# A change to a kernel

A Trainium2 kernel in Tile. Each change is traced through the code before it is run; then its result is given, and at the end why.

## The inputs

From the reference program:

~~~python
D_MODEL = 1024
BATCH = 1
SEQ = 1024
DEPTH = 2
PLE_DIM = 256
ROPE_THETA = 500000.0
MAX_POS_OFFSET = 4096
A_HEAD_DIM = 64
A_HEADS = D_MODEL // (2 * A_HEAD_DIM)
A_ROT = A_HEAD_DIM // 4
A_PATTERNS = ((128, 1), (512, 4), (2048, 16))
B_HEADS = D_MODEL // 128
B_Q_LORA = 3 * D_MODEL // 8
B_KV_LORA = D_MODEL // 4
B_NOPE = 64
B_ROPE = 32
B_V = 64
C_HEAD_DIM = 64
C_HEADS = D_MODEL // (2 * C_HEAD_DIM)
C_ROT = C_HEAD_DIM // 4
D_FF = 256 * math.ceil(8 * D_MODEL / 3 / 256)
CONV_WIDTH = 3
Q_BLOCK = 128
LN_EPS = 1e-5
RMS_EPS = 1e-6
NEG_INF = -1e30
N_AB = (DEPTH + 1) // 2
N_C = DEPTH // 2
ALPHA = (2 * DEPTH) ** 0.25
BETA = (8 * DEPTH) ** -0.25
A_WIDTH = A_HEADS * A_HEAD_DIM
AB_IN = 3 * A_WIDTH + B_Q_LORA + B_KV_LORA + B_ROPE
AB_MIX = A_WIDTH + B_HEADS * B_V
C_QK = C_HEADS * 2 * C_HEAD_DIM
C_MIX = C_HEADS * 2 * C_HEAD_DIM
kernel_name = "hybrid_dilated_mla_diff_encoder"
~~~

The reference program's inputs, by name, type and shape:

~~~text
x: float32 [1, 1024, 1024]
p: float32 [2, 1, 1024, 256]
positions: int32 [1, 1024]
ab_w_in: float32 [1, 1024, 2208]
ab_q_norm: float32 [1, 384]
ab_w_q_up: float32 [1, 384, 768]
ab_kv_norm: float32 [1, 256]
ab_w_kv_up: float32 [1, 256, 1024]
ab_w_out: float32 [1, 1024, 1024]
c_w_qkv: float32 [1, 1024, 3072]
c_lambda: float32 [1, 4, 64]
c_subln: float32 [1, 128]
c_w_out: float32 [1, 1024, 1024]
ln_mix_g: float32 [2, 1024]
ln_mix_b: float32 [2, 1024]
ffn_w_gate: float32 [2, 1024, 2816]
ffn_w_up: float32 [2, 1024, 2816]
ffn_conv_w: float32 [2, 3, 2816]
ffn_conv_b: float32 [2, 2816]
ffn_w_down: float32 [2, 2816, 1024]
ln_ffn_g: float32 [2, 1024]
ln_ffn_b: float32 [2, 1024]
ple_w_gate: float32 [2, 1024, 1024]
ple_w_proj: float32 [2, 256, 1024]
~~~

## The kernel

This version passes the check below. Parts that the changes do not touch are left out, as marked.

~~~python
import math
from contextlib import ExitStack
import concourse.bass as bass
import concourse.tile as tile
from concourse import bass_utils, mybir
from concourse._compat import with_exitstack
F32 = mybir.dt.float32
F32R = mybir.dt.float32r
I32 = mybir.dt.int32
AF = mybir.ActivationFunctionType
ALU = mybir.AluOpType
AX = mybir.AxisListType
P = 128
NT = 8
NK = 8
NF = 22
ALPHA = 4.0 ** 0.25
LN_EPS = 1e-5
RMS_EPS = 1e-6
B_SCALE = 96.0 ** -0.5
LAM_INIT = 0.8 - 0.6 * math.exp(-0.3)
N_UNITS = 36
PE_SLOTS = ((15, 5, 0), (6, 1, 0))
MT_SLOT = (0, 0)
GRP = 2
@with_exitstack
def tile_hybrid_encoder(
# ... lines 28 to 50 left out
    ln_fb: bass.AP,
    w_gate: bass.AP,
    w_up: bass.AP,
    conv: bass.AP,
    w_down: bass.AP,
    w_ple: bass.AP,
    w_pp: bass.AP,
    out: bass.AP,
):
    nc = tc.nc
    cp = ctx.enter_context(tc.tile_pool(name="cp", bufs=1))
    sm = ctx.enter_context(tc.tile_pool(name="sm", bufs=6))
    up = ctx.enter_context(tc.tile_pool(name="up", bufs=N_UNITS))
    ps = ctx.enter_context(tc.tile_pool(name="ps", bufs=2, space=bass.MemoryType.PSUM))
    dr = ctx.enter_context(tc.tile_pool(name="dr", bufs=1, space=bass.MemoryType.DRAM))
    count = [0]
    def nm(s):
        count[0] += 1
        return f"{s}_{count[0]}"
    def unit(s, shape, dt=F32):
        return up.tile(shape, dt, tag="u", name=nm(s))
    def runit(s, shape):
        return unit(s, shape, F32R)
    class Region:
        def __init__(self, kb):
            self.cm = tc.tile_pool(name=nm("rg"), bufs=8 if kb == 3 else 6)
            self.pool = self.cm.__enter__()
        def tile(self, s, shape, dt=F32R):
            return self.pool.tile(shape, dt, tag="r", name=nm(s))
        def raw(self, s, shape):
            return self.pool.tile(shape, F32, tag="raw", name=nm(s), bufs=2)
        def close(self):
            self.cm.__exit__(None, None, None)
    region = [None]
    def new_region(kb):
        if region[0] is not None:
            region[0].close()
        region[0] = Region(kb)
    def rtile(s, shape, dt=F32R):
        return region[0].tile(s, shape, dt)
    def small(s, shape, dt=F32, bufs=6):
        return sm.tile(shape, dt, tag=s, name=nm(s), bufs=bufs)
    def mid1(s, shape, dt=F32, tag="nat"):
        return sm.tile(shape, dt, tag=tag, name=nm(s), bufs=3 if tag == "nat" else 2)
    def mid2(s, shape, dt=F32):
        return sm.tile(shape, dt, tag="mid2", name=nm(s), bufs=4)
    def big(s, shape, dt=F32):
        return sm.tile(shape, dt, tag="big", name=nm(s), bufs=1)
    def bank(s):
        return ps.tile([P, 512], F32, tag="b", name=nm(s), bufs=4)
    def banks2(s):
        return ps.tile([P, 1024], F32, tag="s", name=nm(s), bufs=2)
    def f32(ap):
        return ap.bitcast(F32)
    def blocks(ap):
        return ap.rearrange("p (k q) -> p k q", q=P)
    def tk(t):
        return slice((t % 4) * P, (t % 4) * P + P)
    def pool_copy(o, i):
        nc.gpsimd.tensor_scalar(o, i, 1.0, 1.0, op0=ALU.mult, op1=ALU.mult)
    def lo_part(lo, src, hi):
        nc.vector.tensor_tensor(lo, src, f32(hi), op=ALU.subtract)
    def split(raw, h, l, hi=None, lo=None):
        if hi is nc.scalar:
            nc.scalar.copy(h, raw)
        else:
            pool_copy(h, raw)
        (lo or nc.vector).tensor_tensor(l, raw, f32(h), op=ALU.subtract)
    def load_split(dram, shape, s, make=runit, hi=None, lo=None):
        r = region[0].raw(s + "r", shape)
        nc.sync.dma_start(out=r, in_=dram)
        h, l = make(s + "h", shape), make(s + "l", shape)
        split(r, h, l, hi, lo)
        return h, l
    def mm3(o, lh, ll, rh, rl, start, stop):
        nc.tensor.matmul(o, lhsT=lh, rhs=rh, start=start, stop=False)
        nc.tensor.matmul(o, lhsT=lh, rhs=rl, start=False, stop=False)
        nc.tensor.matmul(o, lhsT=ll, rhs=rh, start=False, stop=stop)
    def transpose(o, i):
        nc.tensor.transpose(o, in_=i, identity=ident)
    ident = cp.tile([P, P], F32, name="ident")
    nc.sync.dma_start(out=ident, in_=ident_in)
    ones = cp.tile([P, P], F32, name="ones")
    nc.vector.memset(ones, 1.0)
    mhalf = cp.tile([P, 1], F32, name="mhalf")
    nc.vector.memset(mhalf, -0.5)
    eps_ln = cp.tile([P, 1], F32, name="eps_ln")
    nc.vector.memset(eps_ln, LN_EPS)
    C2a = cp.tile([P, NT, 16], F32, name="C2a")
    S2a = cp.tile([P, NT, 16], F32, name="S2a")
    C2b = cp.tile([P, NT, 32], F32, name="C2b")
    S2b = cp.tile([P, NT, 32], F32, name="S2b")
    def rope_tables():
        shp = [P, NT, 24]
        post = cp.tile([P, NT], I32, name="post")
        nc.sync.dma_start(out=post, in_=pos)
        posf = cp.tile([P, NT], F32, name="posf")
        nc.vector.tensor_copy(posf, post)
        iv = cp.tile([P, 24], F32, name="iv")
# ... lines 150 to 157 left out
        c2 = 1.9350051879882812e-3
# ... lines 159 to 174 left out
        for half in range(2):
# ... lines 176 to 180 left out
        nc.vector.tensor_copy(S2b[:, :, 16:32], sn[:, :, 8:24])
    def rope(src, dst, c2, s2, n, half):
        shp = [P, n, 2 * half]
        t1 = small("rope1", shp, bufs=2)
        t2 = small("rope2", shp, bufs=2)
        cb = c2.unsqueeze(1).to_broadcast(shp)
        sb = s2.unsqueeze(1).to_broadcast(shp)
        eng = nc.gpsimd
        eng.tensor_tensor(t1, src, cb, op=ALU.mult)
        eng.tensor_tensor(t2[:, :, 0:half], src[:, :, half:2 * half], sb[:, :, 0:half], op=ALU.mult)
        eng.tensor_tensor(t2[:, :, half:2 * half], src[:, :, 0:half], sb[:, :, half:2 * half], op=ALU.mult)
        if len(dst.shape) == 4:
            shp = [P, n, dst.shape[2], 2 * half]
            eng.tensor_tensor(dst, t1.unsqueeze(2).to_broadcast(shp), t2.unsqueeze(2).to_broadcast(shp), op=ALU.add)
        else:
            eng.tensor_tensor(dst, t1, t2, op=ALU.add)
    convt = cp.tile([P, 2, NF, 4], F32, name="convt")
    gain = cp.tile([P, 5], F32, name="gain")
    sub = cp.tile([P, 1], F32, name="sub")
    lam2 = cp.tile([P, 2], F32, name="lam2")
    neglam = cp.tile([P, 1], F32, name="neglam")
    def constants():
        nc.sync.dma_start(out=convt, in_=conv)
        nc.sync.dma_start(out=gain, in_=gain_b)
        nc.sync.dma_start(out=sub, in_=subln)
        nc.vector.tensor_scalar(sub, sub, 1.0 - LAM_INIT, None, op0=ALU.mult)
        lamt = mid1("lamt", [P, 4, 64])
        nc.sync.dma_start(out=lamt, in_=lam_in.partition_broadcast(P))
        for i in range(2):
            nc.vector.tensor_tensor(lamt[:, 2 * i, :], lamt[:, 2 * i, :], lamt[:, 2 * i + 1, :], op=ALU.mult)
            nc.vector.tensor_reduce(out=lam2[:, i:i + 1], in_=lamt[:, 2 * i, :], axis=AX.X, op=ALU.add)
        nc.scalar.activation(lam2, lam2, AF.Exp)
        nc.vector.tensor_tensor(neglam, lam2[:, 1:2], lam2[:, 0:1], op=ALU.subtract)
        nc.vector.tensor_scalar(neglam, neglam, LAM_INIT, None, op0=ALU.subtract)
    mix = [dr.tile([NK, P, 1024], F32, name=f"mix{i}") for i in range(2)]
    pes = [dr.tile([NT, P, 1024], F32, name=f"pes{i}") for i in range(2)]
    xres = dr.tile([NT, P, 1024], F32, name="xres")
    def transposed(xn, put):
        for b in range(2):
            pt = blocks(bank("xt"))
            for j in range(4):
                k = 4 * b + j
                transpose(pt[:, j, :], xn[:, k * P:(k + 1) * P])
            put(b, pt)
    class XTok:
        def __init__(self):
            self.h, self.l, self.raw = [None] * NT, [None] * NT, {}
        def put(self, t, xn):
            self.h[t] = runit("xth", [P, NK, P])
            self.l[t] = runit("xtl", [P, NK, P])
            def put(b, pt):
                h, l = self.h[t][:, 4 * b:4 * b + 4, :], self.l[t][:, 4 * b:4 * b + 4, :]
                nc.scalar.copy(h, pt)
                lo_part(l, pt, h)
            transposed(xn, put)
        def begin(self, t, blk):
            raw = unit("x0r", [P, NK, P])
            self.h[t], self.l[t] = runit("xth", [P, NK, P]), runit("xtl", [P, NK, P])
            blk.w = []
            for i in range(4):
                ks = slice(2 * i, 2 * i + 2)
                nc.sync.dma_start(out=raw[:, ks], in_=xT_in[t, :, ks])
                blk.load_part(i, True)
                nc.scalar.copy(self.h[t][:, ks], raw[:, ks])
                lo_part(self.l[t][:, ks], raw[:, ks], self.h[t][:, ks])
        def load(self, t):
            self.raw[t] = unit("x0r", [P, NK, P])
            nc.sync.dma_start(out=self.raw[t], in_=xT_in[t])
        def split(self, t):
            self.h[t], self.l[t] = runit("xth", [P, NK, P]), runit("xtl", [P, NK, P])
            raw = self.raw.pop(t)
            nc.scalar.copy(self.h[t], raw)
            lo_part(self.l[t], raw, self.h[t])
        def tok(self, k, t):
            return self.h[t][:, k, :], self.l[t][:, k, :]
    class XHalf:
        def __init__(self):
            self.h, self.l = [None] * 2, [None] * 2
        def put(self, t, xn):
            hf = t // 4
            if t % 4 == 0:
                self.h[hf] = [runit("xhh", [P, 2, 512]) for _ in range(4)]
                self.l[hf] = [runit("xhl", [P, 2, 512]) for _ in range(4)]
            def put(b, pt):
                for j in range(2):
                    h = self.h[hf][2 * b + j][:, :, tk(t)]
                    l = self.l[hf][2 * b + j][:, :, tk(t)]
                    nc.scalar.copy(h, pt[:, 2 * j:2 * j + 2, :])
                    lo_part(l, pt[:, 2 * j:2 * j + 2, :], h)
            transposed(xn, put)
        def half(self, k, hf):
            return self.h[hf][k // 2][:, k % 2, :], self.l[hf][k // 2][:, k % 2, :]
    class PT:
        def __init__(self):
            self.h = [runit("pth", [P, 4, 256]) for _ in range(2)]
            self.l = [runit("ptl", [P, 4, 256]) for _ in range(2)]
        def put(self, t, pr):
            sl = slice((t % 2) * P, (t % 2) * P + P)
            def put(b, pt):
                nc.scalar.copy(self.h[b][:, :, sl], pt)
                lo_part(self.l[b][:, :, sl], pt, self.h[b][:, :, sl])
            transposed(pr, put)
        def terms(self):
            return [(k, self.h[k // 4][:, k % 4, :], self.l[k // 4][:, k % 4, :]) for k in range(NK)]
    class PTA:
        def __init__(self, t):
            self.hf, self.base = t // 4, (t % 4) // 2
            self.h = [runit("pth", [P, 4, 256]), runit("pth", [P, 3, 256])]
            self.l = [runit("ptl", [P, 4, 256]), runit("ptl", [P, 3, 256])]
            b, sl = (2, slice(0, P)) if self.base == 0 else (0, slice(P, 256))
            for x in (self.h[1], self.l[1]):
                nc.gpsimd.tensor_scalar(x[:, b, sl], ident, 0.0, 1.0, op0=ALU.mult, op1=ALU.mult)
        def put(self, t, e):
            sl = slice((t % 2) * P, (t % 2) * P + P)
            lo, n = other_tiles(t)
            for x, first, blk, m in ((0, 0, 0, 4), (1, 4, lo - self.base, n)):
                pt = blocks(bank("xt"))
                for j in range(m):
                    transpose(pt[:, j, :], e[:, (first + j) * P:(first + j + 1) * P])
                h, l = self.h[x][:, blk:blk + m, sl], self.l[x][:, blk:blk + m, sl]
                nc.scalar.copy(h, pt[:, 0:m, :])
                lo_part(l, pt[:, 0:m, :], h)
        def terms(self):
            return ([(4 * self.hf + k, self.h[0][:, k, :], self.l[0][:, k, :]) for k in range(4)]
                    + [(4 * (1 - self.hf) + self.base + k, self.h[1][:, k, :], self.l[1][:, k, :]) for k in range(3)])
    def other_tiles(t):
        lo, hi = max(t % 4 - 1, 0), min(t % 4 + 1, 3)
        return lo, hi - lo + 1
    def exp_rows(dst, s, negmax, l):
        nc.scalar.activation(dst, s, AF.Exp, bias=negmax, scale=1.0, accum_out=l)
    def av_pair(vat, odd, pt, oT, q4):
        po = bank("av")[:, 0:256]
        terms = pt.terms()
# ... lines 314 to 320 left out
    class Plan:
        def __init__(self):
            self.at = {}
        def add(self, slot, place, *steps):
            self.at.setdefault((slot, place), []).extend(steps)
        def spread(self, steps, first, last):
            n = last - first + 1
            for j, step in enumerate(steps):
                self.add(first + j * n // len(steps), "mid", step)
        def run(self, slot, place):
            for step in self.at.get((slot, place), ()):
                step()
    def pipeline(items, plan):
        n = len(items)
        items[0].prep()
# ... lines 336 to 356 left out
    class Block64:
        def __init__(self, xt, wdram, is_a):
            self.xt, self.wdram, self.is_a = xt, wdram, is_a
            self.ks, self.v, self.q = [None] * 2, [None] * 2, None
            self.nat = {}
            self.qt = {}
        def load(self, idle=False):
            self.w = []
            for i in range(4):
                self.load_part(i, idle or self.is_a)
        def load_part(self, i, idle):
            if idle:
                hi, lo = nc.gpsimd if i % 2 else nc.scalar, nc.vector
            else:
                hi, lo = nc.gpsimd, nc.gpsimd if i else nc.vector
            self.w.append(load_split(self.wdram[:, 2 * i:2 * i + 2, :], [P, 2, 384], "w", rtile, hi, lo))
        def plan(self, plan, slot, per):
            if slot > 0:
                plan.add(slot - 1, "mid", self.load)
            for t in range(0 if slot > 0 else 1, NT):
                plan.add(slot + per * t, "last" if t == 0 else "mid", lambda t=t: self.project(t))
            plan.add(*((slot + per * (NT - 1), "last") if per == 1 else (slot + per * (NT - 1) + 1, "mid")), lambda: self.keys(NT - 1))
# ... lines 379 to 406 left out
        def keys(self, t):
            nat = self.nat.pop(t)
            pt = bank("kt")[:, 0:P]
            transpose(pt, nat[:, 2:4, :].rearrange("p j d -> p (j d)"))
            for j in range(2):
                h, l = (slice(0, 64), slice(64, 128)) if j == 0 else (slice(64, 128), slice(0, 64))
                ks = self.ks[t // 4][:, j, tk(t)]
                nc.scalar.copy(ks[h], pt[h])
                lo_part(ks[l], pt[h], ks[h])
# ... lines 416 to 426 left out
        def scores(self, qt, i, j):
            s = banks2("s")
            for kh in range(2):
                for hl in range(2):
                    nc.tensor.matmul(s[:, kh * 512:kh * 512 + 512], lhsT=qt[:, hl, i, :], rhs=self.ks[kh][:, j, :],
                                     start=hl == 0, stop=hl == 1)
            return s
    class ItemA:
        def __init__(self, blk, j, t, mask, st):
            self.blk, self.j, self.t, self.mask, self.st = blk, j, t, mask, st
        def prep(self):
            self.qt = self.blk.query(self.t, [self.j])
# ... lines 439 to 460 left out
        def b(self):
            if self.t % 2 == 0:
                self.st["pt"] = self.make_pt()
            self.st["pt"].put(self.t, self.e)
            self.pt = self.st["pt"]
        def make_pt(self):
            return PTA(self.t)
        def c(self):
            if self.j == 0 and self.t == 1:
                self.st["oT"] = unit("oT", [P, 1024])
            oT = self.st["oT"]
            av_pair(lambda k: self.blk.v[k // 4][:, k % 4, self.j * P:(self.j + 1) * P], self.j == 1, self.pt, oT,
                    self.t // 2)
            if self.j == 1 and self.t == NT - 1:
                self.st["sink"](oT)
    class BlockB:
        def __init__(self, cT, group, pair):
            self.cT, self.g, self.pr = cT, group, pair
            self.k = [None] * 2
            self.v = [None] * 2
            self.nat = {}
        def steps(self):
            out = []
            if self.pr % 2 == 0:
                out += [self.g.load] + [lambda t=t: self.g.project(t) for t in range(NT)]
            out.append(self.load)
            out += [lambda t=t: self.project(t) for t in range(NT)]
            return out
        def load(self):
            self.w = self.cT.gain_split(w_kvup[self.pr], [P, 2, 256], 3, "wk")
        def project(self, t):
# ... lines 492 to 512 left out
        def keys(self, t):
            nat = self.nat.pop(t)
            pt = blocks(bank("kt"))
            for j in range(2):
                transpose(pt[0:96, j, :], nat[:, j, :])
            h, l = (x[:, :, tk(t)] for x in self.k[t // 4])
            nc.scalar.copy(h, pt[0:96, 0:2, :])
            lo_part(l, pt[0:96, 0:2, :], h)
    class GroupB:
        def __init__(self, cT, g):
            self.cT, self.g = cT, g
            self.q = [None] * 4
        def load(self):
            self.w = (self.cT.gain_split(w_qup[self.g, :, 0:2, :], [P, 2, 384], 0, "wq")
                      + self.cT.gain_split(w_qup[self.g, :, 2:3, :], [P, 1, 384], 2, "wq"))
# ... lines 528 to 538 left out
    class ItemB:
        def __init__(self, blk, j, t, st):
            self.blk, self.j, self.t, self.st = blk, j, t, st
        def prep(self):
            t = self.t
            pt = bank("qt")[0:96, 0:P]
            transpose(pt, self.blk.g.q[t // 2][:, t % 2, 2 * (self.blk.pr % 2) + self.j, :])
            qt = mid2("qt", [96, 2, P], F32R)
            nc.scalar.copy(qt[:, 0], pt)
            lo_part(qt[:, 1], pt, qt[:, 0])
            self.qt = qt
# ... lines 550 to 562 left out
        def make_pt(self):
            return PT()
        b = ItemA.b
        c = ItemA.c
    class Latent:
        def __init__(self, xt):
            self.xt = xt
            self.rq = cp.tile([P, NT], F32, name="rq")
            self.rkv = cp.tile([P, NT], F32, name="rkv")
            self.kpe = region[0].pool.tile([P, NT, 32], F32, tag="kpe", name="kpe", bufs=1)
            self.cq, self.ckv = [None] * 4, [None] * 2
            self.late = None
        def gain_split(self, dram, shape, k0, s):
            r = region[0].raw(s + "r", shape)
            nc.sync.dma_start(out=r, in_=dram)
            h, l = rtile(s + "h", shape), rtile(s + "l", shape)
            for k in range(shape[1]):
                gk = gain[:, k0 + k:k0 + k + 1]
                nc.gpsimd.tensor_scalar(h[:, k, :], r[:, k, :], gk, 1.0, op0=ALU.mult, op1=ALU.mult)
                nc.vector.scalar_tensor_tensor(l[:, k, :], r[:, k, :], gk, f32(h[:, k, :]), op0=ALU.mult, op1=ALU.subtract)
            return [(h[:, k, :], l[:, k, :]) for k in range(shape[1])]
        def tok(self, k, t):
            if k < 3:
                return tuple(x[:, t % 2, k, :] for x in self.cq[t // 2])
            return tuple(x[:, t % 4, k - 3, :] for x in self.ckv[t // 4])
        def load(self, n, dram):
            self.w = [load_split(dram[:, 2 * i:2 * i + 2, :], [P, 2, n], "wb", rtile, nc.gpsimd if i % 2 else nc.scalar) for i in range(4)]
        def steps(self):
            out = [lambda t=t: self.project(t, 384) for t in range(NT)]
            out += [lambda: self.load(288, w_ckv)]
            out += [lambda t=t: self.project(t, 288) for t in range(NT)]
            out += [self.turn]
            return out
# ... lines 596 to 621 left out
        def turn(self):
            if self.late is None:
                return
            nb, kk, (h, l) = self.late
            self.late = None
            pt = blocks(bank("ct"))
            for j in range(kk):
                transpose(pt[:, j, :], nb[:, j * P:(j + 1) * P])
            nc.scalar.copy(h, pt[:, 0:kk, :])
            lo_part(l, pt[:, 0:kk, :], h)
    class ItemC:
        def __init__(self, blk, t, st):
            self.blk, self.t, self.st = blk, t, st
        def prep(self):
            self.qt = self.blk.query(self.t, [0, 1])
# ... lines 637 to 664 left out
    class LN:
        def __init__(self, g, b):
            gb = big("lngb", [P, 2, 1024])
            self.g, self.b = gb[:, 0, :], gb[:, 1, :]
            nc.sync.dma_start(out=self.g, in_=g.partition_broadcast(P))
            nc.sync.dma_start(out=self.b, in_=b.partition_broadcast(P))
        def __call__(self, x, last=False):
            self.apply(x, self.stats(x), last)
        def stats(self, x, pin=True):
            st = small("st", [P, 2, 6], bufs=3)
            mv = small("mv", [P, 2], bufs=3)
# ... lines 676 to 683 left out
            return mv, rs
        def apply(self, x, stats, last=False):
            mv, rs = stats
            nc.vector.tensor_scalar(x, x, mv[:, 0:1], rs, op0=ALU.subtract, op1=ALU.mult)
            nc.vector.tensor_tensor(x, x, self.g, op=ALU.mult)
            (nc.vector if last else nc.gpsimd).tensor_tensor(x, x, self.b, op=ALU.add)
    class MixTiles:
        def __init__(self, i):
            self.i, self.m = i, {}
        def norm(self, x, n):
            sq = mid2("sq", [P, n, P])
            nc.scalar.activation(sq, x, AF.Square)
            pss = blocks(bank("ss"))[:, 0:n, :]
            nc.tensor.matmul(pss, lhsT=ones, rhs=sq, start=True, stop=True)
            nc.scalar.activation(sq, pss, AF.Ln, bias=eps_ln, scale=1.0 / 128)
            nc.scalar.activation(sq, sq, AF.Exp, scale=-0.5)
            nc.vector.scalar_tensor_tensor(x, x, sub, sq, op0=ALU.mult, op1=ALU.mult)
        def seven(self, t):
            mr = region[0].raw("mr", [P, NK, P])
            nc.sync.dma_start(out=mr[:, 0:7, :], in_=mix[self.i].rearrange("k p q -> p k q")[:, 0:7, t * P:(t + 1) * P])
            if self.i == 1:
                self.norm(mr[:, 0:4], 4)
                self.norm(mr[:, 4:7], 3)
            mh, ml = runit("mh", [P, NK, P]), runit("ml", [P, NK, P])
            split(mr[:, 0:7], mh[:, 0:7], ml[:, 0:7])
            self.m[t] = mr, mh, ml
        def last(self, t, oT):
            mr, mh, ml = self.m[t]
            nc.scalar.copy(mr[:, 7, :], oT[:, t * P:(t + 1) * P])
            if self.i == 1:
                self.norm(mr[:, 7:8], 1)
            split(mr[:, 7:8], mh[:, 7:8], ml[:, 7:8])
            self.m[t] = mh, ml
    def last_plan(plan, i, first, end):
        w, wp, pp = [], [], []
        def load():
            new_region(4)
            for k in range(2):
                wp.append(load_split(w_pp[i, k], [P, 1024], "wp", rtile))
                pp.append(load_split(pT_in[i, :, k, :], [P, 1024], "pp", rtile if k == 0 else runit))
# ... lines 724 to 732 left out
        def weight(k):
            w.append(load_split((w_abo, w_co)[i][k], [P, 1024], "wo", rtile if k > 4 else runit))
        mid, late, hold = PE_SLOTS[i]
# ... lines 736 to 743 left out
        mt = MixTiles(i)
        plan.add(end - MT_SLOT[i], "mid", lambda: mt.seven(0))
        return w, mt
    def mixer_ab(xt):
        mask = big("mask", [P, 1664])
        st = {}
        last = {}
        def sink(i):
            def f(oT):
                if i < 7:
                    nc.sync.dma_start(out=mix[0][i], in_=oT)
                last["oT"] = oT
            return f
# ... lines 757 to 777 left out
        items, plan = [], Plan()
# ... lines 779 to 798 left out
        return w, mt, last["oT"]
    def mixer_c(xt, late):
        new_region(3)
        oT2 = big("oT2", [P, 2, 1024])
        last = {}
        def sink(i):
            def f(oT):
                if i < 7:
                    nc.sync.dma_start(out=mix[1][i], in_=oT)
                last["oT"] = oT
            return f
        blk = [Block64(xt, w_c[i], False) for i in range(8)]
        blk[0].load(True)
        for t in range(NT):
            blk[0].project(t, 2)
            if t == 1:
                late()
        blk[0].keys(NT - 2)
        items, plan = [], Plan()
        for i in range(8):
            sti = {"sink": sink(i), "oT": oT2[:, i % 2, :] if i < 7 else unit("oT", [P, 1024])}
            items += [ItemC(blk[i], t, sti) for t in range(NT)]
            if i < 7:
                blk[i + 1].plan(plan, 8 * i - 1, 1)
            else:
                w, mt = last_plan(plan, 1, 56, 63)
        plan.add(-1, "first", lambda: blk[0].keys(NT - 1))
        plan.add(-1, "last", lambda: blk[1].load(True), lambda: blk[1].project(0))
        pipeline(items, plan)
        return w, mt, last["oT"]
    def out_proj(i, w, mt, oT, xsrc, xt):
        ln = LN(ln_mg[i], ln_mb[i])
        xns, m = [], mt.m
        def load(t):
            if t < NT:
                if t not in m:
                    mt.seven(t)
                mt.last(t, oT)
        def residual(t):
            xns.append(unit("xn", [P, 1024]))
            nc.sync.dma_start(out=xns[t], in_=xsrc[t])
        def linear(t):
            mh, ml = m.pop(t)
            xr = xns[t]
            for n in range(2):
                sl = slice(512 * n, 512 * n + 512)
                po = bank("po")
                for k in range(NK):
                    mm3(po, mh[:, k, :], ml[:, k, :], w[k][0][:, sl], w[k][1][:, sl], k == 0, k == NK - 1)
                nc.vector.scalar_tensor_tensor(xr[:, sl], xr[:, sl], ALPHA, po, op0=ALU.mult, op1=ALU.add)
        load(0)
        for t in range(NT):
            residual(t)
            load(t + 1)
            linear(t)
            if t:
                xt.put(t - 1, xns[t - 1])
            ln(xns[t], t == NT - 1)
        return xns, lambda: xt.put(NT - 1, xns[NT - 1])
    def ffn(i, xt, xns, late, prefetch):
        w = {}
        def load(m):
            if m < 2 * NF:
                w[m] = load_split((w_gate, w_up)[m % 2][i, m // 2], [P, NK, P], "wf", rtile)
        def linear(m, dst, halves=(0, 1)):
            wh, wl = w[m]
            for hf in halves:
                for k in range(NK):
                    xh, xl = xt.half(k, hf)
                    mm3(dst[:, hf * 512:hf * 512 + 512], wh[:, k, :], wl[:, k, :], xh, xl, k == 0, k == NK - 1)
        def down(group, first, before=None):
            for t in range(NT):
                if before:
                    before(t)
                for n in range(2):
                    sl = slice(512 * n, 512 * n + 512)
                    po = bank("pd")
                    for a, (gh, gl, wd) in enumerate(group):
                        mm3(po, gh[:, t * P:(t + 1) * P], gl[:, t * P:(t + 1) * P], wd[0][:, sl], wd[1][:, sl],
                            a == 0, a == len(group) - 1)
                    if first:
                        nc.vector.scalar_tensor_tensor(xns[t][:, sl], xns[t][:, sl], ALPHA, po,
                                                       op0=ALU.mult, op1=ALU.add)
                    else:
                        nc.vector.tensor_tensor(xns[t][:, sl], xns[t][:, sl], po, op=ALU.add)
        load(0)
        load(1)
        group, ready = [], None
        c2 = big("c", [P, 2, 1024])
        done = 0
        for f in range(NF):
            load(2 * f + 2)
            pa = banks2("pa")
            if f == 0:
                pu = banks2("pu")
                for hf in range(2):
                    for m, dst in ((0, pa), (1, pu)):
                        linear(m, dst, (hf,))
                    if hf == 0:
                        late()
            else:
                linear(2 * f, pa)
            if ready is not None:
                down(ready, done == 0)
                done += 1
                ready = None
            c = c2[:, f % 2, :]
            cw = convt[:, i, f, :]
            nc.scalar.activation(c, pa, AF.Identity, bias=cw[:, 3:4], scale=cw[:, 1:2])
            for j, to, src, n in ((0, 1, 512, 511), (2, 0, 512, 512), (0, 512, 0, 512), (2, 512, 1, 511)):
                nc.vector.scalar_tensor_tensor(c[:, to:to + n], pa[:, src:src + n], cw[:, j:j + 1], c[:, to:to + n],
                                               op0=ALU.mult, op1=ALU.add)
            load(2 * f + 3)
            if f:
                pu = banks2("pu")
                linear(2 * f + 1, pu)
            wd = load_split(w_down[i, f], [P, 1024], "wd")
            nc.scalar.activation(c, c, AF.Gelu_apprx_tanh)
            nc.vector.tensor_tensor(c, c, pu, op=ALU.mult)
            gh, gl = runit("gh", [P, 1024]), runit("gl", [P, 1024])
            nc.scalar.copy(gh, c)
            lo_part(gl, c, gh)
            group.append((gh, gl, wd))
            if len(group) == GRP or f == NF - 1:
                ready, group = group, []
        before = prefetch()
        down(ready, False, before)
    class Embedding:
        def __init__(self, i, xns, sink):
            self.i, self.xns, self.sink = i, xns, sink
            self.w, self.st, self.rows = [], {}, {}
        def load(self):
            for k in range(NK):
                self.w.append(load_split(w_ple[self.i, k], [P, 1024], "wg", rtile if k < 3 else runit, nc.scalar,
                                         nc.gpsimd if k % 2 else nc.vector))
            self.ln = LN(ln_fg[self.i], ln_fb[self.i])
            def before(t):
                if t == 2:
                    self.stats(0, False)
                if t == 5:
                    self.apply(0)
                if t == 6:
                    self.stats(1, False)
                if t == 7:
                    self.turn(0)
            return before
        def stats(self, t, pin=True):
            if t < NT:
                pe = unit("pe", [P, 1024])
                nc.sync.dma_start(out=pe, in_=pes[self.i][t])
                self.st[t] = (pe,)
                self.rows[t] = self.ln.stats(self.xns[t], pin)
        def apply(self, t):
            if t < NT:
                self.ln.apply(self.xns[t], self.rows.pop(t), True)
        def norm(self, t):
            self.stats(t)
            self.apply(t)
        def turn(self, t):
            if t < NT:
                tt = XTok()
                tt.put(t, self.xns[t])
                self.st[t] += (tt,)
        def linear(self, t):
            pe, tt = self.st.pop(t)
            xn = self.xns[t]
            sg = unit("sg", [P, 1024])
            pg = banks2("pg")
            for n in range(2):
                sl = slice(512 * n, 512 * n + 512)
                for k in range(NK):
                    xh, xl = tt.tok(k, t)
                    wh, wl = self.w[k]
                    mm3(pg[:, sl], xh, xl, wh[:, sl], wl[:, sl], k == 0, k == NK - 1)
                nc.scalar.activation(sg[:, sl], pg[:, sl], AF.Sigmoid)
                nc.vector.tensor_tensor(sg[:, sl], sg[:, sl], pe[:, sl], op=ALU.mult)
                (nc.vector if t == NT - 1 else nc.gpsimd).tensor_tensor(xn[:, sl], xn[:, sl], sg[:, sl], op=ALU.add)
                if n == 0:
                    self.turn(t + 1)
        def run(self):
            self.apply(1)
            for t in range(NT):
                self.norm(t + 2)
                self.linear(t)
                if t:
                    self.sink(t - 1, self.xns[t - 1])
            return lambda: self.sink(NT - 1, self.xns[NT - 1])
    xt = XTok()
    for i in range(2):
        if i == 0:
            w, mt, oT = mixer_ab(xt)
        else:
            tc.keep_in_program_order(nc.scalar.preload_act_table_set("natural_log_exp_and_others"))
            w, mt, oT = mixer_c(xt, late)
        xh = XHalf()
        xns, late = out_proj(i, w, mt, oT, x_in if i == 0 else xres, xh)
        if i == 0:
            xt = XTok()
            def sink(t, xn):
                nc.sync.dma_start(out=xres[t], in_=xn)
                xt.put(t, xn)
        else:
            def sink(t, xn):
                for n in range(2):
                    nc.sync.dma_start(out=out[t, :, 512 * n:512 * n + 512], in_=xn[:, 512 * n:512 * n + 512])
        emb = Embedding(i, xns, sink)
        ffn(i, xh, xns, late, emb.load)
        late = emb.run()
    late()
    region[0].close()
_INVF_A = [1.0, 0.193922758102417, 0.03760603070259094, 0.00729266507551074, 0.001414213445968926,
           0.00027424818836152554, 5.3182957344688475e-05, 1.0313385246263351e-05]
_INVF_B = [1.0, 0.44036662578582764, 0.193922758102417, 0.08539710193872452, 0.03760603070259094,
           0.016560440883040428, 0.00729266507551074, 0.0032114461064338684, 0.001414213445968926,
           0.0006227724370546639, 0.00027424818836152554, 0.00012076974235242233, 5.3182957344688475e-05,
           2.3419997887685895e-05, 1.0313385246263351e-05, 4.541670477919979e-06]
def _even_odd(a):
    import numpy as np
    return np.concatenate([a[0::2], a[1::2]], 0)
def _layout(inputs):
    import numpy as np
    g = {k: np.asarray(v) for k, v in inputs.items()}
    a = {}
    x = _even_odd(g["x"][0])
# ... lines 1023 to 1033 left out
    def ktiles(w):
        return w.reshape(-1, 128, w.shape[-1])
    wi = g["ab_w_in"][0]
    blocks = []
    for pr in range(4):
# ... lines 1039 to 1059 left out
    cw = np.concatenate([g["ffn_conv_w"], g["ffn_conv_b"][:, None, :]], 1)
# ... lines 1061 to 1065 left out
def kernel(**inputs):
# ... lines 1067 to 1072 left out
    for name, a in _layout(inputs).items():
        arrays[f"in_{name}_dram"] = a
        args.append(nc.dram_tensor(f"in_{name}_dram", a.shape, _mybir.dt.from_np(a.dtype), kind="ExternalInput").ap())
    args.append(nc.dram_tensor("out_0_dram", (8, 128, 1024), F32, kind="ExternalOutput").ap())
# ... lines 1077 to 1081 left out
~~~

## The check

Each version is built for the chip and then run in the instruction-level simulator with its race detector on. The run must end, and the outputs must be finite and agree with the reference within bounds. A version can fail by a data race, a semaphore race, a deadlock, NaN or inf, wrong values, a read of memory that it has not written, or a refusal by the build. The simulator fills memory that was never written with NaN and refuses most reads of bytes that still belong to an earlier tile. Tile gives a tile its slot at its first write; tiles of one tag take their slots in the order in which the code first writes them, while other ready work may be reordered; a deadlock over slots is found when the kernel is built.

## Change 1, to the kernel above

~~~diff
--- before.py
+++ after.py
@@ -73,7 +73,7 @@
         return unit(s, shape, F32R)
     class Region:
         def __init__(self, kb):
-            self.cm = tc.tile_pool(name=nm("rg"), bufs=8 if kb == 3 else 6)
+            self.cm = tc.tile_pool(name=nm("rg"), bufs={2: 16, 3: 8, 4: 6}[kb])
             self.pool = self.cm.__enter__()
         def tile(self, s, shape, dt=F32R):
             return self.pool.tile(shape, dt, tag="r", name=nm(s))
@@ -215,6 +215,8 @@
     mix = [dr.tile([NK, P, 1024], F32, name=f"mix{i}") for i in range(2)]
     pes = [dr.tile([NT, P, 1024], F32, name=f"pes{i}") for i in range(2)]
     xres = dr.tile([NT, P, 1024], F32, name="xres")
+    xmid = [dr.tile([NT, P, 1024], F32, name=f"xmid{i}") for i in range(2)]
+    gated = [dr.tile([NF, P, 1024], F32, name=f"gated{i}") for i in range(2)]
     def transposed(xn, put):
         for b in range(2):
             pt = blocks(bank("xt"))
@@ -253,23 +255,63 @@
             lo_part(self.l[t], raw, self.h[t])
         def tok(self, k, t):
             return self.h[t][:, k, :], self.l[t][:, k, :]
-    class XHalf:
+    def add(o, a, b, op=ALU.add, eng=None):
+        (eng or nc.vector).tensor_tensor(f32(o), f32(a), f32(b), op=op)
+    def split_value(v, h, l, hi=None):
+        if hi is nc.gpsimd:
+            pool_copy(h, v)
+        else:
+            nc.scalar.copy(h, v)
+        lo_part(l, v, h)
+    class XSeven:
         def __init__(self):
-            self.h, self.l = [None] * 2, [None] * 2
+            self.h, self.l, self.t2 = {}, {}, None
+        def make(self, name, n=2):
+            for x in (self.h, self.l):
+                x.setdefault(name, []).extend(runit("x" + name, [P, 2, 512]) for _ in range(n))
         def put(self, t, xn):
-            hf = t // 4
-            if t % 4 == 0:
-                self.h[hf] = [runit("xhh", [P, 2, 512]) for _ in range(4)]
-                self.l[hf] = [runit("xhl", [P, 2, 512]) for _ in range(4)]
+            if t == 0:
+                self.make("b00")
+                self.make("b10")
+            if t == 4:
+                self.make("t1")
+                self.make("b11")
+                self.t2 = [unit("t2", [P, 2, 512]) for _ in range(2)]
+            if t >= 4:
+                t1 = mid2("t1", [P, 4, P])
             def put(b, pt):
                 for j in range(2):
-                    h = self.h[hf][2 * b + j][:, :, tk(t)]
-                    l = self.l[hf][2 * b + j][:, :, tk(t)]
-                    nc.scalar.copy(h, pt[:, 2 * j:2 * j + 2, :])
-                    lo_part(l, pt[:, 2 * j:2 * j + 2, :], h)
+                    src, at = pt[:, 2 * j:2 * j + 2, :], (slice(None), slice(None), tk(t))
+                    if t < 4 or b == 1:
+                        name = ("b00" if b == 0 else "b10") if t < 4 else "b11"
+                        h, l = self.h[name][j][at], self.l[name][j][at]
+                        nc.scalar.copy(h, src)
+                        lo_part(l, src, h)
+                    v = t1[:, 2 * j:2 * j + 2, :] if t >= 4 else None
+                    if t >= 4 and b == 0:
+                        add(v, src, self.h["b00"][j][at], ALU.subtract)
+                        add(v, v, self.l["b00"][j][at], ALU.subtract)
+                        split_value(v, self.h["t1"][j][at], self.l["t1"][j][at])
+                    if t >= 4 and b == 1:
+                        add(self.t2[j][at], src, v, ALU.subtract)
             transposed(xn, put)
-        def half(self, k, hf):
-            return self.h[hf][k // 2][:, k % 2, :], self.l[hf][k // 2][:, k % 2, :]
+        def finish(self):
+            for j in range(2):
+                for n in ("t2", "t3", "t4"):
+                    self.make(n, 1)
+                h, l = ({n: x[j] for n, x in d.items() if len(x) > j} for d in (self.h, self.l))
+                t2 = self.t2[j]
+                t3, t4 = unit("t3", [P, 2, 512]), unit("t4", [P, 2, 512])
+                split_value(t2, h["t2"], l["t2"])
+                add(t3, t2, h["b00"], ALU.subtract)
+                add(t4, h["b10"], t2, ALU.subtract)
+                add(t3, t3, l["b00"], ALU.subtract, nc.gpsimd)
+                add(t4, t4, l["b10"])
+                split_value(t4, h["t4"], l["t4"])
+                split_value(t3, h["t3"], l["t3"])
+            self.t2 = None
+        def tok(self, name, k):
+            return self.h[name][k // 2][:, k % 2, :], self.l[name][k // 2][:, k % 2, :]
     class PT:
         def __init__(self):
             self.h = [runit("pth", [P, 4, 256]) for _ in range(2)]
@@ -854,18 +896,177 @@
             if t:
                 xt.put(t - 1, xns[t - 1])
             ln(xns[t], t == NT - 1)
-        return xns, lambda: xt.put(NT - 1, xns[NT - 1])
-    def ffn(i, xt, xns, late, prefetch):
-        w = {}
-        def load(m):
-            if m < 2 * NF:
-                w[m] = load_split((w_gate, w_up)[m % 2][i, m // 2], [P, NK, P], "wf", rtile)
-        def linear(m, dst, halves=(0, 1)):
-            wh, wl = w[m]
-            for hf in halves:
-                for k in range(NK):
-                    xh, xl = xt.half(k, hf)
-                    mm3(dst[:, hf * 512:hf * 512 + 512], wh[:, k, :], wl[:, k, :], xh, xl, k == 0, k == NK - 1)
+            nc.sync.dma_start(out=xmid[i][t], in_=xns[t])
+        return lambda: xt.put(NT - 1, xns[NT - 1])
+    class Weights:
+        def __init__(self, dram, f):
+            self.dram, self.f = dram, f
+            self.r = None
+        def load(self):
+            self.r = [unit("wf", [P, NK, P]) for _ in range(2)]
+            for r, f in zip(self.r, (self.f, self.f + NF // 2)):
+                nc.sync.dma_start(out=r, in_=self.dram[f])
+        def steps(self, make=None):
+            def sums():
+                (a00, a01), (a10, a11) = ((r[:, 0:4, :], r[:, 4:8, :]) for r in self.r)
+                if make:
+                    s1, s2, s3, s4 = (make("ws", [P, 4, P], F32) for _ in range(4))
+                else:
+                    s12, s34 = (unit("ws", [P, 2, 4, P]) for _ in range(2))
+                    s1, s2, s3, s4 = s12[:, 0], s12[:, 1], s34[:, 0], s34[:, 1]
+                add(s1, a10, a11, ALU.add, nc.gpsimd)
+                add(s3, a00, a10, ALU.subtract, nc.gpsimd)
+                add(s2, s1, a00, ALU.subtract)
+                add(s4, a01, s2, ALU.subtract)
+                self.v = {"a00": a00, "a01": a01, "a11": a11, "s1": s1, "s2": s2, "s3": s3, "s4": s4}
+                self.h, self.l = {}, {}
+            def part(name, hi):
+                def f():
+                    self.h[name], self.l[name] = rtile("wh", [P, 4, P]), rtile("wl", [P, 4, P])
+                    split_value(self.v[name], self.h[name], self.l[name], hi)
+                return f
+            return [sums] + [part(n, hi) for n, hi in (
+                ("a00", None), ("s2", None), ("s3", nc.gpsimd), ("s1", None), ("a01", nc.gpsimd), ("a11", nc.gpsimd), ("s4", None))]
+    class Products:
+        ORDER = ("a00", "s2", "s3", "s1", "a01", "a11", "s4")
+        def __init__(self, w, xt):
+            self.w, self.xt, self.done = w, xt, set()
+        def begin(self):
+            self.s = banks2("pa")
+            self.x, self.v = self.s[:, 0:512], self.s[:, 512:1024]
+        def product(self, name):
+            x, first, dst = {"a00": ("b00", True, "x"), "s2": ("t2", True, "y"), "s3": ("t3", True, "z"), "s1": ("t1", True, "v"),
+                             "a01": ("b10", False, "x"), "a11": ("t4", False, "z"), "s4": ("b11", False, "v")}[name]
+            if name == "a00":
+                self.begin()
+            if name == "s2":
+                self.y = bank("py")
+            if name == "s3":
+                self.z = bank("py")
+            wh, wl = self.w.h[name], self.w.l[name]
+            for k in range(4):
+                xh, xl = self.xt.tok(x, k)
+                mm3(getattr(self, dst), wh[:, k, :], wl[:, k, :], xh, xl, first and k == 0, k == 3 and (not first or dst == "y"))
+        def read(self, name):
+            done = self.done
+            if name == "a00":
+                self.m = mid2("m", [P, 512])
+                nc.scalar.copy(self.m, self.x)
+            elif name == "s2":
+                u = unit("u", [P, 2, 512])
+                self.u2, self.u3 = u[:, 0, :], u[:, 1, :]
+                nc.vector.tensor_tensor(self.u2, self.m, self.y, op=ALU.add)
+            elif name == "s3":
+                nc.vector.tensor_tensor(self.u3, self.u2, self.z, op=ALU.add)
+            done.add(name)
+            if name in ("s1", "s3") and {"s1", "s3"} <= done:
+                nc.vector.tensor_tensor(self.u3, self.u3, self.v, op=ALU.add)
+            if name == "a11":
+                nc.vector.tensor_tensor(self.m, self.u2, self.z, op=ALU.add)
+            elif name == "s4":
+                nc.vector.tensor_tensor(self.u2, self.u2, self.v, op=ALU.add)
+    def ffn(i, xt, late, prefetch):
+        nh = NF // 2
+        w = [Weights((w_gate, w_up)[m % 2][i], m // 2) for m in range(NF)]
+        c2 = big("c", [P, 2, 1024])
+        def gate(f, n, even, odd):
+            c, cw = c2[:, n, :], convt[:, i, f, :]
+            for to, src in ((0, even), (512, odd)):
+                nc.scalar.activation(c[:, to:to + 512], src, AF.Identity, bias=cw[:, 3:4], scale=cw[:, 1:2])
+            for j, to, src, n in ((0, 1, odd[:, 0:511], 511), (2, 0, odd, 512), (0, 512, even, 512), (2, 512, even[:, 1:512], 511)):
+                nc.vector.scalar_tensor_tensor(c[:, to:to + n], src, cw[:, j:j + 1], c[:, to:to + n],
+                                               op0=ALU.mult, op1=ALU.add)
+            nc.scalar.activation(c, c, AF.Gelu_apprx_tanh)
+        def times(n, odd, u):
+            c = c2[:, n, 512 * odd:512 * odd + 512]
+            nc.vector.tensor_tensor(c, c, u, op=ALU.mult)
+        def spill(n, f):
+            nc.sync.dma_start(out=gated[i][f], in_=c2[:, n, :])
+        def use(pr, m, name):
+            f = m // 2
+            if m % 2 == 0:
+                if name == "a11":
+                    gate(f + nh, 1, pr.m, pr.u3)
+                if name == "s4":
+                    gate(f, 0, pr.x, pr.u2)
+            else:
+                if name == "a01":
+                    times(0, 0, pr.x)
+                if name == "a11":
+                    times(1, 0, pr.m)
+                    times(1, 1, pr.u3)
+                    spill(1, f + nh)
+                if name == "s4":
+                    times(0, 1, pr.u2)
+                    spill(0, f)
+        new_region(2)
+        w[0].load()
+        w[1].load()
+        pr = [Products(w[m], xt) for m in range(NF)]
+        steps = [w[m].steps(rtile) for m in range(2)]
+        for j in range(2):
+            steps[0][j]()
+        steps[0][5]()
+        for j in range(2):
+            steps[1][j]()
+        steps[1][5]()
+        order = [(0, "a00"), (0, "a01"), (1, "a00"), (1, "a01"), (0, "s1"), (1, "s1"), (0, "s2"), (1, "s2"), (0, "s3"), (1, "s3"),
+                 (0, "a11"), (1, "a11"), (0, "s4"), (1, "s4")]
+        for m in range(2, NF):
+            order += [(m, name) for name in Products.ORDER]
+        behind = []
+        n2 = {"s1": 4, "s2": 2, "s3": 3, "a11": 6, "s4": 7}
+        for n, (m, name) in enumerate(order):
+            pr[m].product(name)
+            if n == 1:
+                late()
+                for q in ("s1", "s2"):
+                    for a in range(2):
+                        steps[a][n2[q]]()
+                xt.finish()
+            for a, b in behind:
+                pr[a].read(b)
+                use(pr[a], a, b)
+            behind = [(m, name)]
+            if n == 4:
+                w[2].load()
+                w[3].load()
+            if n in (5, 6, 7):
+                q = ("s3", "a11", "s4")[n - 5]
+                for a in range(2):
+                    steps[a][n2[q]]()
+            if n == 8:
+                steps.append(w[2].steps())
+                todo = list(steps[2])
+            if 8 <= n < 14:
+                for step in todo[:2]:
+                    step()
+                todo = todo[2:]
+            if m >= 2 and m + 1 < NF:
+                j = Products.ORDER.index(name)
+                if j == 0:
+                    steps.append(w[m + 1].steps())
+                    steps[-1][0]()
+                    if m + 2 < NF:
+                        w[m + 2].load()
+                steps[-1][j + 1]()
+        for a, b in behind:
+            pr[a].read(b)
+            use(pr[a], a, b)
+        new_region(4)
+        xns = []
+        fs = [f for p in range(nh) for f in (p, p + nh)]
+        ready = {}
+        def load(n):
+            f = fs[n]
+            out = []
+            for dram, hi in ((w_down[i, f], nc.gpsimd), (gated[i][f], nc.scalar)):
+                v = unit("dr", [P, 1024]) if n < 2 * GRP else region[0].raw("dr", [P, 1024])
+                nc.sync.dma_start(out=v, in_=dram)
+                h, l = runit("dh", [P, 1024]), runit("dl", [P, 1024])
+                split_value(v, h, l, hi)
+                out += [h, l]
+            ready[n] = out
         def down(group, first, before=None):
             for t in range(NT):
                 if before:
@@ -873,8 +1074,8 @@
                 for n in range(2):
                     sl = slice(512 * n, 512 * n + 512)
                     po = bank("pd")
-                    for a, (gh, gl, wd) in enumerate(group):
-                        mm3(po, gh[:, t * P:(t + 1) * P], gl[:, t * P:(t + 1) * P], wd[0][:, sl], wd[1][:, sl],
+                    for a, (wh, wl, gh, gl) in enumerate(group):
+                        mm3(po, gh[:, t * P:(t + 1) * P], gl[:, t * P:(t + 1) * P], wh[:, sl], wl[:, sl],
                             a == 0, a == len(group) - 1)
                     if first:
                         nc.vector.scalar_tensor_tensor(xns[t][:, sl], xns[t][:, sl], ALPHA, po,
@@ -883,46 +1084,20 @@
                         nc.vector.tensor_tensor(xns[t][:, sl], xns[t][:, sl], po, op=ALU.add)
         load(0)
         load(1)
-        group, ready = [], None
-        c2 = big("c", [P, 2, 1024])
-        done = 0
-        for f in range(NF):
-            load(2 * f + 2)
-            pa = banks2("pa")
-            if f == 0:
-                pu = banks2("pu")
-                for hf in range(2):
-                    for m, dst in ((0, pa), (1, pu)):
-                        linear(m, dst, (hf,))
-                    if hf == 0:
-                        late()
-            else:
-                linear(2 * f, pa)
-            if ready is not None:
-                down(ready, done == 0)
-                done += 1
-                ready = None
-            c = c2[:, f % 2, :]
-            cw = convt[:, i, f, :]
-            nc.scalar.activation(c, pa, AF.Identity, bias=cw[:, 3:4], scale=cw[:, 1:2])
-            for j, to, src, n in ((0, 1, 512, 511), (2, 0, 512, 512), (0, 512, 0, 512), (2, 512, 1, 511)):
-                nc.vector.scalar_tensor_tensor(c[:, to:to + n], pa[:, src:src + n], cw[:, j:j + 1], c[:, to:to + n],
-                                               op0=ALU.mult, op1=ALU.add)
-            load(2 * f + 3)
-            if f:
-                pu = banks2("pu")
-                linear(2 * f + 1, pu)
-            wd = load_split(w_down[i, f], [P, 1024], "wd")
-            nc.scalar.activation(c, c, AF.Gelu_apprx_tanh)
-            nc.vector.tensor_tensor(c, c, pu, op=ALU.mult)
-            gh, gl = runit("gh", [P, 1024]), runit("gl", [P, 1024])
-            nc.scalar.copy(gh, c)
-            lo_part(gl, c, gh)
-            group.append((gh, gl, wd))
-            if len(group) == GRP or f == NF - 1:
-                ready, group = group, []
-        before = prefetch()
-        down(ready, False, before)
+        for t in range(NT):
+            xns.append(unit("xn", [P, 1024]))
+            nc.sync.dma_start(out=xns[t], in_=xmid[i][t])
+        load(2)
+        load(3)
+        yield xns
+        before = None
+        for n in range(0, NF, GRP):
+            for a in range(n + 2 * GRP, n + 3 * GRP):
+                if a < NF:
+                    load(a)
+            if n + GRP >= NF:
+                before = prefetch()
+            down([ready.pop(a) for a in range(n, n + GRP)], n == 0, before)
     class Embedding:
         def __init__(self, i, xns, sink):
             self.i, self.xns, self.sink = i, xns, sink
@@ -990,8 +1165,8 @@
         else:
             tc.keep_in_program_order(nc.scalar.preload_act_table_set("natural_log_exp_and_others"))
             w, mt, oT = mixer_c(xt, late)
-        xh = XHalf()
-        xns, late = out_proj(i, w, mt, oT, x_in if i == 0 else xres, xh)
+        xh = XSeven()
+        late = out_proj(i, w, mt, oT, x_in if i == 0 else xres, xh)
         if i == 0:
             xt = XTok()
             def sink(t, xn):
@@ -1001,8 +1176,9 @@
             def sink(t, xn):
                 for n in range(2):
                     nc.sync.dma_start(out=out[t, :, 512 * n:512 * n + 512], in_=xn[:, 512 * n:512 * n + 512])
-        emb = Embedding(i, xns, sink)
-        ffn(i, xh, xns, late, emb.load)
+        work = ffn(i, xh, late, lambda: emb.load())
+        emb = Embedding(i, next(work), sink)
+        next(work, None)
         late = emb.run()
     late()
     region[0].close()
~~~

### Trace

1. The hunks, in order.
- `Region`: `bufs={2: 16, 3: 8, 4: 6}[kb]`, tag "r".
- New DRAM tiles `xmid` and `gated`.
- `XHalf` becomes `XSeven`: units `b00`, `b10`, `t1`, `b11`, `t2`, `t3`, `t4` of [P, 2, 512], plus "mid2" scratch.
- `out_proj` stores each `xns[t]` to `xmid[i][t]` and returns only the late put.
- New `Weights`: two raw units, sums, and `rtile` pairs of [P, 4, P].
- New `Products`: one `banks2` tile (`x`, `v`), two `bank` tiles (`y`, `z`), "mid2" `m`, unit `u`.
- `ffn` becomes a generator: a product loop with `gate`, `times`, `spill` on `c2` (tag "big", one buffer), then a down phase that reads `gated` and `xmid`.
- The main loop calls `next(work)` twice around `Embedding`.

2. Algebra. Is the seven-product scheme right? `put` forms t1 = B01 - B00 and t2 = B11 - t1. `finish` forms t3 = t2 - B00 = B11 - B01 and t4 = B10 - t2. The sums are s1 = A10+A11, s2 = s1-A00, s3 = A00-A10, s4 = A01-s2. With U2 = A00·B00 + s2·t2, the results should be:
- C00 = A00·B00 + A01·B10, in `x`;
- C01 = U2 + s1·t1 + s4·B11, in `u2`;
- C10 = U2 + s3·t3 + A11·t4, in `m`;
- C11 = U2 + s3·t3 + s1·t1, in `u3`.

The reads match provided `m` copies `x` before a01 accumulates, `u3` takes `z` before a11 does and `u3` takes `v` before s4 does. The formulas close; their timing is examined below.

3. PSUM groups. `first and k == 0` starts a group. For `x`, a00 starts and a01 adds; `z` has s3 then a11; `v` has s1 then s4. `x` and `v` are columns 0:512 and 512:1024 of a 4 KiB tile, so they are separate 2 KiB banks. One group's start therefore does not clear the other's bits: the Trainium skill's PSUM page limits the cleared region to one bank. The same page allows a synchronised read of a partial sum. No bank sharing arises.

4. Operands. `add(v, src, ...)` has one PSUM input, `src`. The additions into `u2`, `u3` and `m` also take one PSUM input each. GpSimd's work in `sums`, `finish` and `pool_copy` is on SBUF only. No engine breaks a memory rule here.

5. Region slots before the loop. Region 2 has 16 "r" slots. `steps[0]` takes 4 sums, an a00 pair and an a01 pair: 8. `steps[1]` takes the same: 16 exactly. At n = 1, after product (0,a01), the pairs of (0,a00) and (0,a01) can be released, so both s1 pairs fit. Their splits free two s1 raws for the s2 pair of block 0. That split frees one more. The second tile of block 1's s2 pair then needs (1,a00), whose matmuls at n = 2 depend on nothing later: their weights and `b00` are written and the second `banks2` slot can be had. Other ready work may be reordered, so no cycle is shown.

6. Units at `finish`. Live are `b00`, `b10`, `t1`, `b11` (16), raw `t2` (2) and raw weights (4): 22. Round j = 0 adds 6 plus two transients, then drops three: 27. Round j = 1 reaches 35. The pool has 36, so this count shows no cycle.

7. Order of the ordinary blocks, m = 2 and 3. `ORDER` is a00, s2, s3, s1, a01, a11, s4, with `read` one product behind. The copy of `x` follows s2 and precedes a01. `u3` takes `z` after s1 is issued and before a11. Block 2's s4 is read while block 3's a00 runs, so `gate` for f = 1 is issued before block 3's a01 reaches `times`. The steady state is correct.

8. First pair. The order differs: (0,a00), (0,a01), (1,a00), (1,a01), (0,s1), and so on. Does `m` still hold A00·B00? Each trip runs `pr[m].product(name)` first, then `for a, b in behind`.
- n = 0 issues (0,a00) with nothing behind.
- n = 1 issues (0,a01), adding into `x`, and only afterwards runs `read("a00")`: `nc.scalar.copy(self.m, self.x)`.

The tracked dependency puts the copy after that addition, so `m` receives C00. At n = 3 the same happens to block 1. U2 is too large by A01·B10, and C01, C10 and C11 of f = 0 and f = 11 are wrong for gate and up alike. This is a value fault on every schedule.

9. First pair, consumers. Who writes `c2[:, 0, 0:512]` before `times` reads it?
- n = 3 issues (1,a01), and `behind` becomes `[(1, "a01")]`.
- n = 4 issues (0,s1), then runs `use(pr[1], 1, "a01")`. Here m is odd and f = 0, so `times(0, 0, pr.x)` runs: `nc.vector.tensor_tensor(c, c, u, op=ALU.mult)`.

The only writer that should precede it is `gate(0, 0, ...)`, called from `use` on (0,"s4"). That product is n = 12 and its read is at n = 13. The other `gate` call on this pair is for (0,"a11"), read at n = 11, and writes `c2[:, 1]`.

So at n = 4 no instruction has written any byte of `c2`. The first instruction to touch it multiplies it by `u` in place and reads 512 columns that this tile never received.

10. Could those bytes hold something valid? `c2 = big("c", [P, 2, 1024])` uses tag "big" with `bufs=1`. That slot was last used by `LN`'s `lngb` in `out_proj`, of the same 8 KiB shape. The bytes are therefore the earlier gain and bias data, not the new tile's, which is the read the simulator refuses. If it went on, `gate(0, 0)` at n = 13 would overwrite the product and drop the up factor of C00.

11. Could reordering save it? `gate(0, 0)` is traced later and writes bytes that the earlier `times` reads and writes, so the dependency holds it after `times`. No schedule moves it first.

12. Remaining places. For blocks 2 and 3, `gate` precedes `times` (step 7). `gated[i][f]` is written by `spill` for all 22 f before `load` reads it. `xmid` is written in `out_proj` before the down phase reads it. `emb` is bound before the second `next(work, None)` calls `prefetch`. `before` is None until the last group, as `down` allows.

13. Weighing. Two faults are certain on every schedule. The copy of `x` after a01 (step 8) gives finite wrong values, visible only when outputs are compared. The read of `c2` at n = 4, before any write (steps 9 to 11), is stopped when the instruction runs, in the first FFN. The forecast is a refused read of memory that the tile has not written.

Verdict before the run: it reads memory that it has not written, or goes out of bounds (chance of passing: 3 in 100).

### Result

The version read memory that it had not written, or went out of bounds.

~~~text
RuntimeError: Attempt to read data for sbuf tensor c_2458_10345 (id: 1682) accessed memory that's potentially conflicting with
  - lngb_2353_9583 (line 98, id: 1607)
~~~

## Trying a fix

Steps 9 and 10 found it: `c_2458_10345` (id 1682) is `c2`, multiplied before `gate` wrote it, and `lngb_2353_9583` (id 1607, line 98) is the earlier "big" tile. The repair must put `times` after `gate` and also cure step 8's late copy.

~~~diff
--- before.py
+++ after.py
@@ -991,6 +991,4 @@
                     gate(f, 0, pr.x, pr.u2)
             else:
-                if name == "a01":
-                    times(0, 0, pr.x)
                 if name == "a11":
                     times(1, 0, pr.m)
@@ -998,4 +996,5 @@
                     spill(1, f + nh)
                 if name == "s4":
+                    times(0, 0, pr.x)
                     times(0, 1, pr.u2)
                     spill(0, f)
@@ -1018,4 +1017,7 @@
         n2 = {"s1": 4, "s2": 2, "s3": 3, "a11": 6, "s4": 7}
         for n, (m, name) in enumerate(order):
+            if name == "a01" and behind == [(m, "a00")]:
+                pr[m].read("a00")
+                behind = []
             pr[m].product(name)
             if n == 1:
~~~

In every pair, `gate(f, 0)` now precedes both `times(0, ...)` calls, and `m` copies `x` before a01 adds to it. `x` shares its tile with `v`, which is held until s4 anyway, so no PSUM slot is kept longer. The early copy takes one of four "mid2" slots before `late()` and waits only for a00. What remains open is a hidden fault in the down phase or rounding beyond the bounds; passing is the likelier outcome. Chance of passing: 82 in 100.

The patched version stopped with an error in the simulator.

~~~text
RuntimeError: Attempt to read from psum tensor pa_2480_10390 but that data is in the middle of an accumulation group. 
~~~

### A second try, on top of the first

The run no longer shows the `c2` fault, which had hidden another; the first cause was not contradicted. `pa_2480_10390` comes from `banks2("pa")` and holds `x` and `v`. `product` gives `stop` only when `not first or dst == "y"`, so a00, s3 and s1 leave `x`, `z` and `v` open, yet `read` uses each before a01, a11 or s4 closes it. The early copy of `x` is the first such read; ordinary blocks make the same one. The change's `stop` argument set this off. This repair closes all seven products before they are read. Own groups overwrite, so `read` must add the partials: C00 in place in `x`, s1 into `u2` as well, U3 kept in `u3` for C10, and C11 in the spent bank `y`.

~~~diff
--- before.py
+++ after.py
@@ -936,6 +936,6 @@
             self.x, self.v = self.s[:, 0:512], self.s[:, 512:1024]
         def product(self, name):
-            x, first, dst = {"a00": ("b00", True, "x"), "s2": ("t2", True, "y"), "s3": ("t3", True, "z"), "s1": ("t1", True, "v"),
-                             "a01": ("b10", False, "x"), "a11": ("t4", False, "z"), "s4": ("b11", False, "v")}[name]
+            x, dst = {"a00": ("b00", "x"), "s2": ("t2", "y"), "s3": ("t3", "z"), "s1": ("t1", "v"),
+                      "a01": ("b10", "x"), "a11": ("t4", "z"), "s4": ("b11", "v")}[name]
             if name == "a00":
                 self.begin()
@@ -947,5 +947,5 @@
             for k in range(4):
                 xh, xl = self.xt.tok(x, k)
-                mm3(getattr(self, dst), wh[:, k, :], wl[:, k, :], xh, xl, first and k == 0, k == 3 and (not first or dst == "y"))
+                mm3(getattr(self, dst), wh[:, k, :], wl[:, k, :], xh, xl, k == 0, k == 3)
         def read(self, name):
             done = self.done
@@ -961,7 +961,10 @@
             done.add(name)
             if name in ("s1", "s3") and {"s1", "s3"} <= done:
-                nc.vector.tensor_tensor(self.u3, self.u3, self.v, op=ALU.add)
+                nc.vector.tensor_tensor(self.y, self.u3, self.v, op=ALU.add)
+                nc.vector.tensor_tensor(self.u2, self.u2, self.v, op=ALU.add)
+            if name == "a01":
+                nc.vector.tensor_tensor(self.x, self.m, self.x, op=ALU.add)
             if name == "a11":
-                nc.vector.tensor_tensor(self.m, self.u2, self.z, op=ALU.add)
+                nc.vector.tensor_tensor(self.m, self.u3, self.z, op=ALU.add)
             elif name == "s4":
                 nc.vector.tensor_tensor(self.u2, self.u2, self.v, op=ALU.add)
@@ -987,5 +990,5 @@
             if m % 2 == 0:
                 if name == "a11":
-                    gate(f + nh, 1, pr.m, pr.u3)
+                    gate(f + nh, 1, pr.m, pr.y)
                 if name == "s4":
                     gate(f, 0, pr.x, pr.u2)
@@ -993,5 +996,5 @@
                 if name == "a11":
                     times(1, 0, pr.m)
-                    times(1, 1, pr.u3)
+                    times(1, 1, pr.y)
                     spill(1, f + nh)
                 if name == "s4":
~~~

Each product now ends its group before any read, and each first partial is consumed before the second product overwrites its bank. `m` survives until a01 has used it, and every vector instruction has one PSUM input. The bank `y` lives on to a11's use: two blocks hold two `y` and two `z`, exactly the four "b" slots, released before the next block needs them. The unexercised down phase and the rounding bounds remain the main risks, so passing is likely. Chance of passing: 81 in 100.

The patched version passed the check.

The pass confirms that the patched version satisfies the check; it was not run on a chip, and no hunk was tested alone. It cures the early multiply but gives up adding second products in PSUM, and `times(0, 0, pr.x)` now waits for s4 in every pair. That multiply follows the last read of `v`, so the first try's "no PSUM slot is kept longer" is not exact: the odd block's tile is held for one more vector instruction. "The run no longer shows the `c2` fault" proved little: the early copy at n = 1, likely the refused read, precedes n = 4.

## Why change 1 failed

Two rules decide the case. A tile must be written before it is read, and tracked dependencies follow code order, so a later `gate` cannot move in front; before the change, `c` was written from `pa` before `pu` multiplied it. The check also refuses a PSUM read inside an open accumulation group, as the second message shows; the old loop read only closed groups.

On a chip the first fault would do harm (not run): the gate would overwrite the stale product, so the up factor of that half would be lost. The second is a rule of the check, since the Trainium skill's PSUM page allows a synchronised read of a partial sum.

The trace in hindsight. Step 9 decided the first run: it carried the one-behind reads through the first pair by hand. Step 10 named the slot's earlier owner.

Steps 3 and 7 missed the second fault. Step 3 took the chip's leave for a partial-sum read as enough, and step 7 called the steady state correct, although ordinary blocks copy `x` while its group is open and read `z` and `v` in the same way.

Step 8's late copy follows from the code, but no run showed it by itself. In the failing version that copy came after a01 had closed the group, so it would not have met the refusal. Moving it forward for the first pair exposed the open group earlier, at n = 1. The patched version keeps the early copy and closes each product. The first run reached the product loop, so the build found no slot deadlock, as steps 5 and 6 expected.

To carry over. When a special first-trip order is given to work whose reads trigger consumers by product name, run those consumers through that order by hand. Check that each in-place update comes after the write that fills its tile, and that each partial sum is read before the next product changes its bank and, under this check with matmuls issued as here, only after a `stop` has closed its group.
